# A change to a kernel

A Trainium2 kernel in raw Bass. Each change is traced through the code before it is run; then its result is given, and at the end why.

## The inputs

From the reference program:

~~~python
D_MODEL = 1024
BATCH = 1
SEQ = 256
DEPTH = 1
MOBA_HEADS = 8
MOBA_HEAD_DIM = 64
MOBA_BLOCK = 256
MOBA_TOPK = 3
MOBA_Q_CHUNK = 32
GLA_HEADS = 4
GLA_DK = D_MODEL // 2 // GLA_HEADS
GLA_DV = D_MODEL // GLA_HEADS
GLA_GATE_RANK = 16
GLA_GATE_TAU = 16.0
GLA_CHUNK = 64
T5_BUCKETS = 32
T5_MAX_DIST = 128
D_FF = 4 * D_MODEL
EPS = 1e-6
MOBA_WIDTH = MOBA_HEADS * MOBA_HEAD_DIM
GLA_K_WIDTH = GLA_HEADS * GLA_DK
GLA_V_WIDTH = GLA_HEADS * GLA_DV
IN_SPLIT_SIZES = (MOBA_WIDTH, MOBA_WIDTH, MOBA_WIDTH,
                  GLA_K_WIDTH, GLA_K_WIDTH, GLA_V_WIDTH, GLA_GATE_RANK, GLA_V_WIDTH,
                  D_MODEL, D_MODEL)
IN_SPLIT_POINTS = tuple(sum(IN_SPLIT_SIZES[:i + 1]) for i in range(len(IN_SPLIT_SIZES) - 1))
D_IN = sum(IN_SPLIT_SIZES)
DEPTH_2 = 2
N_EVEN = (DEPTH_2 + 1) // 2
N_ODD = DEPTH_2 // 2
RMS_EPS = 1e-6
LN_EPS = 1e-5
W_A = D_MODEL
CONV_K = 31
A_GROUPS = 8
H_B = 4
DQK_B = D_MODEL // (2 * H_B)
DV_B = D_MODEL // H_B
W_B = H_B * DV_B
def setup_inputs(seed=0):
    out = dict(first_inputs(seed))
    for name, value in second_inputs(seed + 1).items():
        if name != "x":
            out[name + "_2"] = value
    return out
def setup_inputs(seed=0):
    import zlib
    import numpy as np
    out = dict(_drawn_inputs(seed))
    spreads = {}
    factors = {'moba_q_norm_g': 5.94,
     'moba_k_norm_g': 7.471,
     'even_conv_b_2': 3.439,
     'even_gn_b_2': 6.295,
     'even_hn_g_2': 2.911,
     'odd_g_q_2': 8.0,
     'odd_g_kv_2': 4.124}
    for name, (base, spread) in spreads.items():
        noise = np.random.default_rng([zlib.crc32(name.encode()), seed]).standard_normal(out[name].shape)
        drawn = base * np.exp(spread * noise) if base else spread * noise
        out[name] = jnp.asarray(drawn.astype(out[name].dtype))
    for name, factor in factors.items():
        out[name] = (out[name] * factor).astype(out[name].dtype)
    return out
~~~

## The kernel

This version passes the check below. Parts that the changes do not touch are left out, as marked.

~~~python
import math
from contextlib import ExitStack
import concourse.bass as bass
from concourse import mybir
F32 = mybir.dt.float32
F32R = mybir.dt.float32r
I32 = mybir.dt.int32
ALU = mybir.AluOpType
ACT = mybir.ActivationFunctionType
AX = mybir.AxisListType
P = 128
TOK = 256
NT = TOK // P
# ... lines 14 to 35 left out
def program(nc, A, out):
    ctx = ExitStack()
    with ctx:
        def sb(name, shape, dt=F32, c=ctx):
            return c.enter_context(nc.sbuf_tensor(name, shape, dt))
        sems = {}
        def sem(name):
            if name not in sems:
                sems[name] = ctx.enter_context(nc.semaphore(name))
            return sems[name]
        w_in, e_in, o_in = A["w_in"][0], A["even_w_in_2"][0], A["odd_w_in_2"][0]
        CH, UN, CI = [], [], {}
# ... lines 48 to 71 left out
        for name, n0 in [("gq", 1536), ("gk", 2048), ("gv0", 2560), ("gv1", 3072),
# ... lines 73 to 75 left out
        for n in range(2):
            chunk(f"bm{n}", A["w_branch_moba"][0], 512 * n, 512, 4, "ym")
            chunk(f"bg{n}", A["w_branch_gla"][0], 512 * n, 512, 8, "yg")
        for part in (range(0, 4), range(4, 8)):
            for n in range(2):
                chunk(f"wo{n}", A["w_out"][0], 512 * n, 512, 8, "mix", part)
        for n in range(8):
            chunk(f"up{n}", A["w_up"][0], 512 * n, 512, 8, "n2")
        for n in range(2):
            chunk(f"dn{n}", A["w_down"][0], 512 * n, 512, 32, "u")
        if STAGES >= 2:
# ... lines 87 to 90 left out
            for part in (range(8, 16), range(0, 8)):
                for n in range(2):
                    chunk(f"ey{n}", A["even_w_out_2"][0], 512 * n, 512, 16, "ey", part)
        if STAGES >= 3:
            ukv, uq = A["odd_w_ukv_2"][0], A["odd_w_uq_2"][0]
# ... lines 96 to 110 left out
            chunk("ofd", A["odd_w_fd_2"][0], 0, 512, 4, "fr")
            for part in (range(8, 12), range(0, 8)):
                for n in range(2):
                    chunk(f"oy{n}", A["odd_w_out_2"][0], 512 * n, 512, 12, "oy", part)
# ... lines 115 to 119 left out
        AUX += [("glT",), ("qk0", 0), ("qk0", 1)] + [("qk1", p, i) for i in range(2) for p in range(2)]
# ... lines 121 to 152 left out
        ident, zeros = sb("ident", [P, P]), sb("zeros", [P, P])
# ... lines 154 to 161 left out
        acc = [ctx.enter_context(nc.psum_tensor(f"acc{i}", [P, 512], F32)) for i in range(4)]
# ... lines 163 to 166 left out
        c1 = ExitStack()
        t5x = sb("t5x", [33, 8], c=c1)
        t5p = sb("t5p", [33, 2, 8], F32R, c=c1)
# ... lines 170 to 173 left out
        B0, B1 = sb("B0", [P, 8, P], c=c1), sb("B1", [P, 8, TOK], c=c1)
        QKN = sb("QKN", [P, 2, NT, 512], c=c1)
        QKT = sb("QKT", [P, 2, 4, TOK], c=c1)
        PR = sb("PR", [P, 8 * 384], c=c1)
        PT = sb("PT", [P, 24, P], c=c1)
        MV = sb("MV", [P, NT, 512], c=c1)
        GQK = sb("GQK", [P, 2, NT, 512], c=c1)
        c1t = ExitStack()
        GAH, GAL = [sb(f"GA{i}", [P, NT, 4, P], F32R, c=c1t) for i in range(2)]
        GVL = sb("GVL", [P, NT, D], F32R, c=c1t)
# ... lines 184 to 192 stand in the diff
        gst = sb("gst", [P, NT, 4], c=c1)
        c1.close()
        def flat(ap):
            while len(ap.shape) > 2:
                ap = ap.rearrange("p a b -> p (a b)") if len(ap.shape) == 3 else \
                    ap.rearrange("p a b c -> p (a b c)") if len(ap.shape) == 4 else \
                    ap.rearrange("p a b c d -> p (a b c d)")
            return ap
# ... lines 201 to 204 left out
        onehot = flat(GQK[0:33, 0, 0:1])
# ... lines 206 to 212 left out
        PTQ = PT[:, :].rearrange("p (q b) k -> p q b k", b=3)
# ... lines 214 to 222 left out
        if STAGES >= 2:
# ... lines 224 to 278 left out
            TAP_ROWS = [slice(32 * g, 32 * g + 31) for g in range(3)]
# ... lines 280 to 336 left out
        def bank(key):
            return aux[PLACE[key] % 4]
# ... lines 339 to 341 left out
        def aux_free(ins, key):
            ins.then_inc(sem(f"aux_free{PLACE[key] % 4}"), 1)
# ... lines 344 to 346 left out
        def aux_done(e, key):
# ... lines 348 to 351 left out
            e.wait_ge(sem(f"aux_free{i % 4}"), i // 4 + 1)
        def acc_wait(e, c, t):
            if t == 0:
                e.wait_ge(sem("tile0_done"), CI[c] + 1)
            else:
                e.wait_ge(sem("units_used"), CH[CI[c]]["units"][-1] + 1)
# ... lines 358 to 363 left out
        def joined_bank(e, n, m):
            if m < 2:
                acc_wait(e, f"up{n}", m)
                return acc[2 * (CI[f"up{n}"] % 2) + m]
            aux_wait(e, ("up", n, m - 2))
            return bank(("up", n, m - 2))
# ... lines 370 to 415 left out
        def halves(key):
            return bank(key)[:, :].rearrange("p (k t) -> p k t", k=2)
        X_BEFORE = (1, 2, 4)
        OUT_PARTS = ((slice(0, 512), slice(512, 1024)), (slice(0, 512), slice(512, 832), slice(832, 1024)))
        block = ctx.enter_context(nc.Block())
        @block.sync
        def _(sp):
            def load_input(n):
                cs = (slice(0, P), slice(P, 2 * P), slice(2 * P, 512), slice(512, 1024))[n]
                sp.dma_start(H[:, :, cs], A["x"][0].rearrange("(t p) d -> p t d", p=P)[:, :, cs]
                             ).then_inc(sem(f"x_in{n}"), 16)
            load_input(0)
            for u, (w, k, nk, n0, nn) in enumerate(UN):
# ... lines 429 to 432 left out
                dst = raw[slot(u)][:, 0:nk * nn]
                if len(w.shape) == 2:
                    dst = dst.rearrange("p (k n) -> p k n", k=nk)
                    src = w[k * P:(k + nk) * P, n0:n0 + nn].rearrange("(k p) n -> p k n", p=P)
                else:
                    d = w.shape[2]
                    dst = dst.rearrange("p (k h d) -> p k h d", k=nk, d=d)
                    for i in range(nk - 1):
                        sp.dma_start(dst[:, i], w[(k + i) * P:(k + i + 1) * P, n0 // d:(n0 + nn) // d]
                                     ).then_inc(sem(f"raw_in{slot(u)}"), 16)
                    dst, src = dst[:, nk - 1], w[(k + nk - 1) * P:(k + nk) * P, n0 // d:(n0 + nn) // d]
                sp.dma_start(dst, src).then_inc(sem(f"raw_in{slot(u)}"), 16)
# ... lines 445 to 450 left out
        def _(pool):
            chain = Chain(pool, "pool_chain")
            pool.memset(n1g_in[:, :], 0.0).then_inc(sem("n1g_zero"), 1)
            pool.memset(vec_in[:, :], 0.0).then_inc(sem("vec_zero"), 1)
            chain(pool.memset(ident[:, :], 0.0))
            pool.affine_select(out=ident[:, :], in_=ident[:, :], compare_op=ALU.not_equal, fill=1.0, base=0,
                               pattern=[[-1, P]], channel_multiplier=1).then_inc(sem("ident"), 1)
            pool.wait_ge(sem("vec_zero"), 1)
# ... lines 459 to 470 stand in the diff
            pool.wait_ge(sem("t5_in"), 32)
            pool.tensor_copy(ONEHOT, onehot).then_inc(sem("onehot"), 1)
            aux_done(pool, ("bias",))
            pool.dma_start(A["skew"][:, 0], bias_rows).then_inc(sem("bias_out"), 16)
            pool.wait_ge(sem("bias_out"), 16)
            for a in range(2):
                src = bass.AP(tensor=A["skew"].tensor, offset=A["skew"].offset + 512 * P * a,
# ... lines 478 to 483 left out
            if STAGES >= 2:
# ... lines 485 to 487 left out
                rows = A["dft_s"].rearrange("n (a c) -> n a c", a=2)
                pool.memset(TAPS, 0.0)
                chain(pool.memset(FW, 0.0))
                for g in range(3):
                    pool.dma_start(SOB[TAP_ROWS[g], 0, :], A["even_conv_w_2"][0]).then_inc(sem("wcv_in"), 16)
                    pool.dma_start(SOB[TAP_ROWS[g], 1, 0:256].rearrange("p (a c) -> p a c", a=2), rows[0:31, :, 0:P]
                                   ).then_inc(sem("wcv_in"), 16)
                for j, (p0, r0, n) in enumerate(F_ROWS):
                    pool.dma_start(FT[p0:p0 + n, j].rearrange("p (a c) -> p a c", a=2), rows[r0:r0 + n, :, 0:P]).then_inc(sem("ft_in"), 16)
                odd = A["dft_s"].rearrange("(f two) (a c) -> f two a c", two=2, a=2)
# ... lines 498 to 501 left out
                pool.dma_start(gbias[:, :], A["even_b_gate_2"][0].partition_broadcast(P)).then_inc(sem("gbias_in"), 16)
                pool.dma_start(cvb[:, :], A["even_conv_b_2"][0].partition_broadcast(P)).then_inc(sem("cvb_in"), 16)
                for n in range(2):
                    aux_done(pool, ("ws", n))
                    cs = slice(512 * n, 512 * n + 512)
# ... lines 507 to 509 left out
                pool.dma_start(gng[:, :], A["even_gn_g_2"][0].partition_broadcast(P)).then_inc(sem("gn_in"), 16)
                pool.dma_start(gnb[:, :], A["even_gn_b_2"][0].partition_broadcast(P)).then_inc(sem("gn_in"), 16)
                def swap_halves(n):
                    for b in BLOCK_ORDER:
                        aux_done(pool, ("fx", n, b))
                        for a in range(2):
                            own, other = slice(64 * a, 64 * a + 64), slice(64 - 64 * a, 128 - 64 * a)
# ... lines 517 to 519 left out
                pool.dma_start(A["skew"][0, 0:4], flat(RM)).then_inc(sem("rm_out"), 16)
                pool.wait_ge(sem("rm_out"), 16)
                rows = bass.AP(tensor=A["skew"].tensor, offset=A["skew"].offset, ap=[[0, P], [512, 4], [1, 512]])
                pool.dma_start(MB.rearrange("p h d t -> p h (d t)"), rows).then_inc(sem("mb_in"), 16)
# ... lines 524 to 532 left out
                pool.dma_start(post_g, A["even_g_post_2"][0].partition_broadcast(P)).then_inc(sem("post_in"), 16)
            if STAGES >= 3:
                pool.wait_ge(sem("h_out"), 4)
                pool.dma_start(pos_i[:, :], A["positions_2"][0].rearrange("(t p) -> p t", p=P),
                               allow_slow_non_contiguous=True).then_inc(sem("pos_in"), 16)
                pool.dma_start(invf[:, :], A["inv_freq"].partition_broadcast(P)).then_inc(sem("pos_in"), 16)
                pool.dma_start(dft_s[:, :], A["dft_s"].rearrange("(t p) n -> p t n", p=P)).then_inc(sem("dft_in"), 16)
                pool.dma_start(dft_c[:, :], A["dft_c"].rearrange("a p n -> p a n")).then_inc(sem("dft_in"), 16)
                pool.dma_start(post2[:, :], A["odd_g_post_2"][0].partition_broadcast(P)).then_inc(sem("post_in"), 16)
        @block.scalar
        def _(act):
# ... lines 544 to 550 left out
            def pump(c, ahead=SPLIT - 1):
                last = min(CH[CI[c]]["units"][-1] + ahead, len(UN) - 1)
                while at[0] <= last:
                    u = at[0]
                    act.wait_ge(sem(f"raw_in{slot(u)}"), 16 * loads_by(u))
                    if u >= SPLIT:
                        act.wait_ge(sem("units_used"), u - SPLIT + 1)
                    act.activation(w_view(whi[u % SPLIT], u), w_view(raw[slot(u)], u), ACT.Copy
                                   ).then_inc(sem("hi_done"), 1)
                    at[0] += 1
# ... lines 561 to 581 left out
            def rms(i, t):
                return stat[:, 2 * i + t:2 * i + t + 1]
            TABLES = {ACT.Sigmoid: "sigmoid_and_others", ACT.Silu: "silu_and_others"}
            def copy_out(c, dst, t, func=ACT.Copy, scale=1.0):
                if func in TABLES:
                    use(TABLES[func])
                acc_wait(act, c, t)
                acc_free(act.activation(dst, acc_of(c, t), func, scale=scale), c)
            act.wait_ge(sem("n1g_zero"), 1)
            act.dma_start(n1g_in[0:8, :], A["norm1_g"][0].rearrange("(r c) -> r c", c=P)).then_inc(sem("n1g_in"), 16)
            use("natural_log_exp_and_others")
            act.wait_ge(sem("vec_zero"), 1)
            for name, key in VEC_LOADS[1::2]:
                r, n = VEC_ROWS[name]
                act.dma_start(vec_in[r:r + n, :], A[key][0].rearrange("(r c) -> r c", c=P)).then_inc(sem("vec_in"), 16)
            for name, key in (("mq", "moba_q_norm_g"), ("mk", "moba_k_norm_g")):
                r = VEC_ROWS[name][0]
                for i in range(2):
                    act.dma_start(vec_in[r:r + 1, 64 * i:64 * i + 64], A[key]).then_inc(sem("vec_in"), 16)
# ... lines 601 to 603 left out
            for k in range(2):
                aux_wait(act, ("n1a", k))
                act.activation(a_hi[:, k], bank(("n1a", k))[:, 0:TOK], ACT.Copy, scale=n1g[:, k:k + 1]
# ... lines 607 to 618 left out
            for w, c in enumerate(("mq", "mk")):
                pump(c)
                for t in range(NT):
                    acc_wait(act, c, t)
                    act.activation(QKN[:, w, t], acc_of(c, t), ACT.Square, scale=rms(0, t)).then_inc(sem("q_square"), 1)
# ... lines 624 to 626 left out
            for t in range(NT):
                copy_out("mv", MV[:, t], t, scale=rms(0, t))
            pump("glow")
            act.wait_ge(sem("gl_zero"), 1)
            for t in range(NT):
                acc_wait(act, "glow", t)
                act.activation(GV[:, t, 768:1024], acc_of("glow", t)[:, 0:256], ACT.Copy, scale=rms(0, t))
                acc_free(act.activation(gl[:, t].rearrange("p (a r) -> p a r", a=2)[:, :, 0:16],
                                        acc_of("glow", t)[:, 256:272].unsqueeze(1).to_broadcast([P, 2, 16]),
                                        ACT.Copy, scale=rms(0, t)), "glow")
            pump("gq")
# ... lines 638 to 644 stand in the diff
                    ins = act.activation(PX[:, h], PX[:, h], ACT.Exp, bias=pst[:, 0, t, h:h + 1],
# ... lines 646 to 655 stand in the diff
                for i in range(2):
                    ins = act.activation(T1[:, 2 * j + i], halves(("gz", j))[:, i], ACT.Abs,
                                         bias=gain("gbias", 2 * j + i))
                chain(ins)
                act.activation(T1[:, 2 * j:2 * j + 2], T1[:, 2 * j:2 * j + 2], ACT.Exp, scale=-1.0
# ... lines 661 to 666 stand in the diff
            act.wait_ge(sem("g_border"), 2)
            act.activation(T2, T2, ACT.Exp, scale=1.0 / 16).then_inc(sem("g_exp"), 1)
            act.activation(T4, T3, ACT.Exp, scale=-1.0 / 16).then_inc(sem("g_exp"), 1)
            def probabilities_out(n0, n1):
                for i in range(n0, n1):
                    q0 = TURNED_Q[i]
                    if i < 2:
                        dst, src = PTQ[:, q0:q0 + 4, 0, ::-1], bank(("pt", i))[:, :].rearrange("p (q k) -> p q k", q=4)
                    else:
                        dst, src = PTQ[:, q0:q0 + 2, 1:3, ::-1], bank(("pt", i))[:, :].rearrange("p (q b k) -> p q b k", q=2, b=2)
                    aux_wait(act, ("pt", i))
                    aux_free(act.activation(dst, src, ACT.Copy), ("pt", i))
            probabilities_out(0, 2)
            pump("gv0")
            for t in range(NT):
                copy_out("gv0", GV[:, t, 0:512], t, scale=rms(0, t))
# ... lines 683 to 686 left out
            for t in range(NT):
                copy_out("gv1", GV[:, t, 512:768], t, scale=rms(0, t))
            for t in range(NT):
                aux_wait(act, ("ga", t))
                aux_free(act.activation(flat(GA[:, t]), bank(("ga", t))[:, :], ACT.Copy), ("ga", t))
            aux_wait(act, ("ga", 2))
            act.activation(flat(GXH), bank(("ga", 2))[:, :], ACT.Copy).then_inc(sem("gx_hi"), 1)
# ... lines 694 to 697 left out
            for n in range(2):
# ... lines 699 to 703 left out
                for t in range(NT):
                    copy_out(f"go{n}", SGO[:, t, 512 * n:512 * n + 512], t, ACT.Silu, rms(0, t))
            for t in range(NT):
                for i in range(2):
                    aux_wait(act, ("o", t, i))
                    aux_free(act.activation(OG[:, t, 512 * i:512 * i + 512], bank(("o", t, i))[:, :], ACT.Copy),
# ... lines 710 to 717 left out
            for w, c in enumerate(("gm", "gg")):
                for n in range(2):
                    pump(f"{c}{n}")
                    for t in range(NT):
                        copy_out(f"{c}{n}", SG[:, w, t, 512 * n:512 * n + 512], t, ACT.Sigmoid, rms(0, t))
# ... lines 723 to 738 left out
            for n in range(9):
                if n < 8:
                    pump(f"up{n}")
                    for b in range(2 if n == 0 else 0):
                        copy_out("up0", RL[:, 0, b], b, ACT.Relu)
# ... lines 744 to 754 left out
            if STAGES >= 2:
# ... lines 756 to 759 left out
                for n in range(2):
                    key, cs = ("ws", n), slice(512 * n, 512 * n + 512)
                    aux_wait(act, key)
                    act.activation(WS[0:64, 0, cs], bank(key)[0:64, :], ACT.Copy, scale=64.0)
                    act.activation(SOB[64:128, 0, cs], bank(key)[64:128, :], ACT.Copy, scale=64.0)
                    aux_free(act.activation(WS[64:128, 1, cs], bank(key)[64:128, :], ACT.Copy, scale=-64.0), key)
            pump("dn1", 3)
            if STAGES >= 2:
                def squares(c, i, n, t):
                    acc_wait(act, f"{c}{n}", t)
                    act.activation(junk[:, 512 * t:512 * t + 512], acc_of(f"{c}{n}", t), ACT.Square,
                                   accum_out=ystat[:, i, t, n:n + 1]).then_inc(sem("y_squared"), 1)
                    if t == 1 or n == 1:
                        act.wait_ge(sem("y_squared"), 4 * i + 2 * n + t + 1)
# ... lines 774 to 791 left out
                for t in range(NT):
                    copy_out("ea0", AV[:, t, 0:512], t, scale=rms(2, t))
                pump("eg")
                for t in range(NT):
                    acc_wait(act, "eg", t)
                    act.activation(EZB[:, t], acc_of("eg", t)[:, 0:256], ACT.Copy, scale=rms(2, t)
# ... lines 798 to 801 left out
                chain(act.activation(flat(RX), bank(("gat", 1))[0:4, :], ACT.Abs))
                chain(act.activation(flat(RX), flat(RX), ACT.Exp, scale=-1.0))
                act.activation(flat(RX), flat(RX), ACT.Ln, bias=epsc[0:4, 2:3]).then_inc(sem("eg_ln"), 1)
                for t in range(NT):
                    copy_out("eb0", ETMP[:, t], t, ACT.Sigmoid, rms(2, t))
                pump("ea1")
                def middle_rows(n):
                    cs = slice(512 * n, 512 * n + 512)
                    if n == 1:
                        aux_wait(act, ("fx", 0, 1))
                    for t, own, other in ((0, slice(0, 64), slice(64, P)), (1, slice(64, P), slice(0, 64))):
# ... lines 813 to 817 left out
                def channels_out(c, w):
                    for b in range(2):
                        acc_wait(act, c, b)
# ... lines 821 to 890 left out
                def values_hi(n):
                    for t in range(NT):
                        acc_wait(act, f"ev{n}", t)
                        act.activation(EVH[:, t, 2 * n:2 * n + 2, 0:256], acc_of(f"ev{n}", t).rearrange("p (h v) -> p h v", h=2),
                                       ACT.Copy, scale=rms(2, t)).then_inc(sem("ev_hi"), 1)
# ... lines 896 to 945 left out
            if STAGES >= 3:
# ... lines 947 to 963 left out
                for w, (c, n) in enumerate((("oq", 384), ("okv", 256))):
# ... lines 965 to 971 left out
                    for t in range(NT):
                        acc_wait(act, c, t)
# ... lines 974 to 988 left out
                for t in range(NT):
                    acc_wait(act, "of", t)
                    act.activation(FXH[:, t], acc_of("of", t), ACT.Copy, scale=rms(3, t)).then_inc(sem("fx_hi"), 1)
# ... lines 992 to 1000 left out
                def heads_turned(c, dst, h0, scale):
                    pump(c)
                    for b in range(2):
                        acc_wait(act, c, b)
# ... lines 1005 to 1028 left out
                for t in range(NT):
                    copy_out("oqr", XN[:, t, 512:1024], t)
# ... lines 1031 to 1035 left out
                for j in range(4):
                    aux_wait(act, ("qrT", j))
                    aux_free(act.activation(QRT[:, 2 * j:2 * j + 2], halves(("qrT", j)), ACT.Copy), ("qrT", j))
                pump("ofd")
                use("natural_log_exp_and_others")
                def exponentials(h):
# ... lines 1042 to 1046 left out
                    aux_free(ins, ("os", h))
                def turned(h):
                    aux_wait(act, ("opt", h))
                    aux_free(act.activation(flat(OPT[h % 3]), bank(("opt", h))[:, :], ACT.Copy), ("opt", h))
# ... lines 1051 to 1062 left out
                pump("oy1")
                use("natural_log_exp_and_others")
                for t in range(NT):
                    acc_wait(act, "oy0", t)
                    act.activation(junk[:, 512 * t:512 * t + 512], acc_of("oy0", t), ACT.Square,
                                   accum_out=ystat[:, 1, t, 0:1]).then_inc(sem("y_squared"), 1)
                act.wait_ge(sem("y_squared"), 6)
                chain(act.activation(ystat[:, 1, :, 0], ystat[:, 1, :, 0], ACT.Identity, scale=1.0 / D,
                                     bias=epsc[:, 0:1]))
                for t in range(NT):
                    acc_wait(act, "oy1", t)
                    act.activation(junk[:, 512 * t:512 * t + 512], acc_of("oy1", t), ACT.Square,
                                   accum_out=ystat[:, 1, t, 1:2]).then_inc(sem("y_squared"), 1)
                    act.wait_ge(sem("y_squared"), 7 + t)
# ... lines 1077 to 1083 left out
        def _(dve):
            chain = Chain(dve, "dve_chain")
            at = [0]
            def pump(c, ahead=SPLIT - 1, between=None):
                last = min(CH[CI[c]]["units"][-1] + ahead, len(UN) - 1)
                while at[0] <= last:
                    u = at[0]
                    at[0] += 1
                    if u not in BY_POOL:
                        lo_part(dve, u).then_inc(sem("lo_done"), 1)
                        if between:
                            between()
            def split_lo(name, ks, g=None):
                for j in range(ks[0] // 2, (ks[-1] + 2) // 2):
# ... lines 1098 to 1107 left out
                    aux_free(ins, key)
            def rms(i, t):
                return stat[:, 2 * i + t:2 * i + t + 1]
            def add_to_h(c, n, t):
                acc_wait(dve, c, t)
# ... lines 1113 to 1118 left out
            dve.memset(gl[:, :, :], 0.0).then_inc(sem("gl_zero"), 1)
# ... lines 1120 to 1122 left out
            aux_free(dve.tensor_copy(n1g[:, :], bank(("n1g",))[:, 0:8]), ("n1g",))
            pump("mq", -7)
            for k in range(2):
# ... lines 1126 to 1128 left out
                aux_free(dve.scalar_tensor_tensor(out=a_lo[:, k], in0=bank(key)[:, 0:TOK], scalar=n1g[:, k:k + 1],
# ... lines 1130 to 1138 left out
            for w, c in enumerate(("mq", "mk")):
                pump(c)
                if w == 0:
                    aux_wait(dve, ("vec",))
                    aux_free(dve.tensor_copy(vec[:, :], bank(("vec",))[:, 0:P]), ("vec",))
# ... lines 1144 to 1146 left out
                else:
                    aux_wait(dve, ("bias",))
                    dve.wait_ge(sem("rstd"), 1)
                    aux_free(dve.tensor_copy(bias_rows, bank(("bias",))[0:8, :]), ("bias",))
# ... lines 1151 to 1155 left out
                for t in range(NT):
                    acc_free(dve.scalar_tensor_tensor(out=QKN[:, w, t].rearrange("p (h d) -> p h d", h=8),
                                                      in0=acc_of(c, t).rearrange("p (h d) -> p h d", h=8),
                                                      scalar=rms(0, t),
# ... lines 1160 to 1162 left out
            for w in range(2):
                for j in range(2):
                    key = ("qkT", w, j)
                    aux_wait(dve, key)
                    dst = QKT[:, w, 2 * j:2 * j + 2].rearrange("p k (t q) -> p (k t) q", t=2)
                    src = bank(key)[:, :].rearrange("p (k q) -> p k q", k=4)
                    aux_free(dve.tensor_scalar(dst[:, :, ::-1] if w == 0 else dst, src, gain(("mq", "mk")[w], 0),
                                               (0.125, 1.0)[w], ALU.mult, ALU.mult), key)
            pump("gq")
            dve.wait_ge(sem("bias_in"), 32)
            for p in range(2):
                key = ("qk0", p)
                aux_wait(dve, key)
                aux_free(dve.tensor_tensor(P0[:, 4 * p:4 * p + 4], bank(key)[:, :].rearrange("p (h s) -> p h s", h=4),
                                           B1[:, 4 * p:4 * p + 4, P:TOK], ALU.add), key)
            aux_done(dve, ("qk0", 1))
# ... lines 1179 to 1184 stand in the diff
                    aux_wait(dve, key)
                    aux_free(dve.tensor_tensor(P1[:, hs], halves(key), B1[:, hs], ALU.add), key)
            for i in range(2):
                for p in range(2):
                    aux_done(dve, ("qk1", p, i))
            dve.tensor_reduce(pst[:, 0, 1], P1, AX.X, ALU.max, negate=True).then_inc(sem("p_max"), 1)
            def normalise(t, PX, n):
                dve.wait_ge(sem("p_exp"), t + 1)
# ... lines 1193 to 1199 stand in the diff
            pump("gk")
            for j in range(2):
                dve.wait_ge(sem("gz_abs"), j + 1)
                for i in range(2):
                    ins = dve.tensor_scalar(T2[:, 2 * j + i], halves(("gz", j))[:, i], gain("gbias", 2 * j + i), 0.0,
                                            ALU.add, ALU.min)
                aux_free(ins, ("gz", j))
            for j in range(2):
# ... lines 1208 to 1222 left out
            for j in range(2):
                hs = slice(2 * j, 2 * j + 2)
# ... lines 1225 to 1227 left out
                aux_free(dve.scalar_tensor_tensor(out=BQ[:, hs], in0=halves(("gqT", j))[:, :, P:TOK], scalar=128.0 ** -0.5,
                                                  in1=T2[:, hs, P:TOK], op0=ALU.mult, op1=ALU.mult), ("gqT", j))
            dve.wait_ge(sem("g_exp"), 2)
            for j in range(2):
                hs = slice(2 * j, 2 * j + 2)
                aux_wait(dve, ("gkT", j))
                dve.tensor_tensor(KI[:, hs], halves(("gkT", j)), T4[:, hs], ALU.mult)
                aux_free(dve.tensor_tensor(BK[:, hs], halves(("gkT", j))[:, :, 0:P], T2[:, hs, 0:P], ALU.mult), ("gkT", j))
# ... lines 1236 to 1240 left out
            aux_free(dve.tensor_tensor(flat(GXL), bank(("ga", 2))[:, :], flat(GXH).bitcast(F32), ALU.subtract), ("ga", 2))
# ... lines 1242 to 1254 left out
            for t in range(NT):
                for h in range(4):
                    hs = slice(256 * h, 256 * h + 256)
# ... lines 1258 to 1265 left out
            for n in range(2):
                cs = slice(512 * n, 512 * n + 512)
                pump(f"bm{n}")
                for t in range(NT):
                    acc_done(dve, f"gm{n}", t)
                    acc_wait(dve, f"bm{n}", t)
# ... lines 1272 to 1275 left out
                for t in range(NT):
                    acc_done(dve, f"gg{n}", t)
                    acc_wait(dve, f"bg{n}", t)
# ... lines 1279 to 1293 left out
            for n in range(9):
                if n < 8:
# ... lines 1296 to 1298 left out
                    for m in (2, 3, 0, 1) if n else ():
# ... lines 1300 to 1305 left out
                        else:
                            aux_free(ins, ("up", n, m - 2))
# ... lines 1308 to 1320 left out
            for n in range(2):
# ... lines 1322 to 1324 left out
                for t in range(NT):
                    hs = H[:, t, 512 * n:512 * n + 512]
                    acc_wait(dve, f"dn{n}", t)
# ... lines 1328 to 1336 left out
            if STAGES >= 2:
# ... lines 1338 to 1346 left out
                for t in range(NT):
                    acc_wait(dve, "eg", t)
# ... lines 1349 to 1542 left out
                def times_gain(c, n, i, g, tmp):
                    if n == 0:
                        dve.wait_ge(sem("post_in"), 16 * (i + 1))
                    for t in range(NT):
                        dve.wait_ge(sem("y_squared"), 4 * i + 2 * n + t + 1)
# ... lines 1548 to 1561 left out
                def add_tile(t):
                    dve.wait_ge(sem("y_squared"), 3 + t)
# ... lines 1564 to 1571 left out
            if STAGES >= 3:
                def tile_lo(t, js):
                    ts = slice(P * t, P * t + P)
                    for j in js:
# ... lines 1576 to 1583 left out
                        aux_free(ins, key)
# ... lines 1585 to 1613 left out
                def rotate(dst, src, t, n):
# ... lines 1615 to 1622 left out
                    dve.tensor_tensor(dst[:, :, 0:32], a, b, ALU.subtract)
                    chain(dve.tensor_tensor(dst[:, :, 32:64], c, d, ALU.add))
# ... lines 1625 to 1633 left out
                for t in range(NT):
                    dve.wait_ge(sem("fx_hi"), t + 1)
                    acc_free(dve.scalar_tensor_tensor(out=FXL[:, t], in0=acc_of("of", t), scalar=rms(3, t),
# ... lines 1637 to 1641 left out
                def values(n):
                    pump(f"ov{n}", 3 - n)
                    for t in range(NT):
                        acc_wait(dve, f"ov{n}", t)
# ... lines 1646 to 1650 left out
                chain(dve.tensor_copy(KRH[:, :], bank(("krT",))[:, 0:TOK]))
                aux_free(dve.tensor_tensor(KRL[0:64, :], bank(("krT",))[0:64, 0:TOK], KRH[0:64, :].bitcast(F32),
# ... lines 1653 to 1655 left out
                for j in range(2):
                    gs = slice(2 * j, 2 * j + 2)
# ... lines 1658 to 1661 left out
                for j in range(2):
# ... lines 1663 to 1667 left out
                    aux_free(ins, key)
                def heads_lo(c, i, hi, lo, h0, scale):
                    for b in range(2):
                        hs = slice(h0 + 2 * b, h0 + 2 * b + 2)
# ... lines 1672 to 1696 left out
                for t in range(NT):
                    acc_done(dve, "ozd", t)
                    acc_wait(dve, "ofd", t)
# ... lines 1700 to 1703 left out
                def heads_out(p):
                    key = ("opv", p)
                    aux_wait(dve, key)
                    for h in (2 * p, 2 * p + 1):
                        for t in range(NT):
                            b = bank(key)[:, :].rearrange("p (h t d) -> p h t d", h=2, t=2)[:, h % 2, t]
# ... lines 1710 to 1712 left out
                    aux_free(ins, key)
# ... lines 1714 to 1722 left out
                chain(dve.reciprocal(orec[:, 7], osum[:, 7]))
                heads_out(2)
                split_lo("yd", range(4))
                heads_out(3)
                split_lo("yc", range(6))
                pump("oy0", -2)
                split_lo("yc", range(6, 8))
                pump("oy0")
# ... lines 1731 to 1737 stand in the diff
                        acc_done(dve, f"oy{n}", t)
                    for cs in OUT_PARTS[t]:
                        dve.scalar_tensor_tensor(out=H[:, t, cs], in0=YTMP2[:, t, cs], scalar=yrms[:, 1, t:t + 1],
                                                 in1=H[:, t, cs], op0=ALU.mult, op1=ALU.add).then_inc(sem("h_out"), 1)
        @block.tensor
        def _(pe):
            done = [0]
            def product(c, n0=0, n1=None, tiles=range(NT)):
                i, ch = CI[c], CH[CI[c]]
                if i >= 2 and n0 == 0:
                    pe.wait_ge(sem(f"acc_free{i % 2}"), 2 * (i // 2))
                seen = None
                for u in ch["units"][n0:n1]:
                    if tiles[-1] == 1:
                        assert u == done[0]
                        done[0] += 1
                    _, k0, nk, _, nn = UN[u]
                    lo_wait(pe, u)
                    hi = w_view(whi[u % SPLIT], u).rearrange("p (k n) -> p k n", k=nk)
                    lo = w_view(wlo[u % SPLIT], u).rearrange("p (k n) -> p k n", k=nk)
                    for t in tiles:
                        for k in range(nk):
                            ah, al, key = act_tile(ch["acts"], k0 + k)
                            if key[0] == "on":
                                key = ("on", t, key[1])
                            if (t == 0 or key[0] == "on") and key != seen:
                                aux_done(pe, key)
                                seen = key
                            ts = slice(t * P, t * P + P)
                            first = u == ch["units"][0] and k == 0
                            last = u == ch["units"][-1] and k == nk - 1
                            pe.matmul(acc_of(c, t), ah[:, ts], hi[:, k], start=first, stop=False)
                            pe.matmul(acc_of(c, t), ah[:, ts], lo[:, k], start=False, stop=False)
                            ins = pe.matmul(acc_of(c, t), al[:, ts], hi[:, k], start=False, stop=last)
                        if t == 0 and u == ch["units"][-1]:
                            ins.then_inc(sem("tile0_done"), 1)
                        if t == 1:
                            ins.then_inc(sem("units_used"), 1)
            def product_heads(c):
# ... lines 1777 to 1780 left out
                for j, u in enumerate(ch["units"]):
# ... lines 1782 to 1787 left out
                    for m in range(nn // P):
                        h, cs = nn // P * j + m, slice(P * m, P * m + P)
# ... lines 1790 to 1794 left out
                                ins.then_inc(sem("tile0_done"), 1)
# ... lines 1796 to 1798 left out
            def product_turned(c, n0=0, n1=None):
# ... lines 1800 to 1802 left out
                for u in ch["units"][n0:n1]:
# ... lines 1804 to 1810 left out
                    for m in range(4):
                        cs = slice(P * m, P * m + P)
# ... lines 1813 to 1820 left out
                            ins.then_inc(sem("tile0_done"), 1)
                    ins.then_inc(sem("units_used"), 1)
            def product_joined(n):
# ... lines 1824 to 1826 left out
                dst = [acc[2 * (i % 2)], acc[2 * (i % 2) + 1]] + [take(("up", n, j)) for j in range(2)]
                for u in ch["units"]:
# ... lines 1829 to 1834 left out
                    for m in (2, 3, 0, 1):
                        cs = slice(P * m, P * m + P)
                        for k in range(nk):
                            pe.matmul(dst[m][:, :].rearrange("p (a t) -> p a t", a=2), hi[:, k, cs], a_both[:, :, k0 + k],
                                      start=k0 + k == 0, stop=False, skip_group_check=True)
                            ins = pe.matmul(dst[m][:, 0:TOK], lo[:, k, cs], a_hi[:, k0 + k], start=False, stop=k0 + k == 7,
                                            skip_group_check=True)
                        if u == ch["units"][-1] and m == 0:
                            ins.then_inc(sem("tile0_done"), 1)
                        elif u == ch["units"][-1] and m >= 2:
                            give(ins, ("up", n, m - 2))
                    ins.then_inc(sem("units_used"), 1)
            order = [0]
            def take(key):
                assert AUX[order[0]] == key, (AUX[order[0]], key)
                i = order[0]
                order[0] += 1
                if i >= 4:
                    pe.wait_ge(sem(f"aux_free{i % 4}"), i // 4)
                return aux[i % 4]
            def give(ins, key):
                ins.then_inc(sem(f"aux_ready{PLACE[key] % 4}"), 1)
            def idle_turns(b, n):
                for _ in range(n):
                    pe.transpose(b[:, 0:P], ident[:, :], ident[:, :])
            def turn(name, ks, src, first=None):
                for j in range(ks[0] // 2, (ks[-1] + 2) // 2):
                    key = ("tr", name, j)
                    b = take(key)
                    if first and 2 * j == ks[0]:
                        first(b)
                    for i in range(min(2, ks[-1] + 1 - 2 * j)):
                        for t in range(NT):
                            ins = pe.transpose(b[:, TOK * i + P * t:TOK * i + P * t + P], src(2 * j + i, t), ident[:, :])
                    give(ins, key)
# ... lines 1870 to 1874 left out
            pe.wait_ge(sem("ident"), 1)
            idle_turns(acc[3], 5)
            pe.wait_ge(sem("n1g_in"), 16)
            b = take(("n1g",))
            give(pe.transpose(b[:, 0:P], n1g_in[:, :], ident[:, :]), ("n1g",))
            idle_turns(acc[3], 1)
            for k in range(2):
                pe.wait_ge(sem(f"x_in{k}"), 16)
                b = take(("n1a", k))
                for t in range(NT):
                    ins = pe.transpose(b[:, P * t:P * t + P], H[:, t, P * k:P * k + P], ident[:, :])
                give(ins, ("n1a", k))
# ... lines 1887 to 1896 left out
            b = take(("vec",))
            give(pe.transpose(b[:, 0:P], vec_in[:, :], ident[:, :]), ("vec",))
            product("mk")
            pe.wait_ge(sem("t5_split"), 1)
            b = take(("bias",))
            pe.wait_ge(sem("onehot"), 1)
            pe.matmul(b[0:8, :], t5p[:, 0], ONEHOT, start=True, stop=False)
            give(pe.matmul(b[0:8, :], t5p[:, 1], ONEHOT, start=False, stop=True), ("bias",))
            product("mv")
            for w, c in enumerate(("mq", "mk")):
                for t in range(NT):
                    acc_done(pe, c, t)
                for j in range(2):
                    b = take(("qkT", w, j))
                    for i in range(2):
                        for t in range(NT):
                            k = 2 * j + i
                            ins = pe.transpose(b[:, TOK * i + P * t:TOK * i + P * t + P],
                                               QKN[:, w, t, P * k:P * k + P], ident[:, :])
                    give(ins, ("qkT", w, j))
            product("glow")
            product("gq")
            for t in range(NT):
# ... lines 1920 to 1926 stand in the diff
                    aux_done(pe, ("qkT", w, j))
            def logits(out_ap, p, hp, t, ns):
                rows = slice(64 * p, 64 * p + 64)
                return pe.matmul(out_ap, QKT[rows, 0, hp, P * t:P * t + P], QKT[rows, 1, hp, 0:ns],
                                 start=True, stop=True)
            dst = [take(("qk0", p)) for p in range(2)]
            for hp in range(4):
# ... lines 1934 to 1961 stand in the diff
                    b = take(("pt", i))
                    pe.wait_ge(sem("p_normed"), 1 if i < 2 else 2)
                    q0 = TURNED_Q[i]
                    for r in range(4):
                        src = P0[:, q0 + r] if i < 2 else P1[:, q0 + r // 2, P * (r % 2):P * (r % 2) + P]
                        ins = pe.transpose(b[:, P * r:P * r + P], src, ident[:, :])
                    give(ins, ("pt", i))
            turn_probabilities(0, 2)
            for w, c in enumerate(("gq", "gk")):
                for t in range(NT):
                    acc_done(pe, c, t)
                for j in range(2):
                    b = take((c + "T", j))
                    for i in range(2):
                        for t in range(NT):
                            k = 2 * j + i
                            ins = pe.transpose(b[:, TOK * i + P * t:TOK * i + P * t + P],
                                               GQK[:, w, t, P * k:P * k + P], ident[:, :])
                    give(ins, (c + "T", j))
# ... lines 1981 to 1984 left out
            for j in range(2):
                key = ("tr", "ym", j)
                b = take(key)
# ... lines 1988 to 1996 left out
                give(ins, key)
            for key in (("gqT", 0), ("gqT", 1), ("gkT", 0), ("gkT", 1)):
                aux_done(pe, key)
            for t in range(NT):
                b = take(("ga", t))
# ... lines 2002 to 2004 left out
                give(ins, ("ga", t))
            b = take(("ga", 2))
            for h in range(4):
                ins = pe.matmul(b[:, P * h:P * h + P], BK[:, h], BQ[:, h], start=True, stop=True)
            give(ins, ("ga", 2))
# ... lines 2010 to 2013 left out
            for t in range(NT):
                pe.wait_ge(sem("ga_lo"), t + 1)
                for i in range(2):
                    b = take(("o", t, i))
                    for h in (2 * i, 2 * i + 1):
                        for u in range(t + 1):
                            o, vs = b[:, TOK * (h % 2):TOK * (h % 2) + TOK], slice(256 * h, 256 * h + 256)
# ... lines 2021 to 2024 left out
                    give(ins, ("o", t, i))
# ... lines 2026 to 2057 left out
            if STAGES >= 2:
                pe.wait_ge(sem("taps_lo"), 2)
                for n in range(2):
                    b = take(("ws", n))
                    give(pe.matmul(b[:, :], fw[:, :], taps[:, 512 * n:512 * n + 512], start=True, stop=True), ("ws", n))
# ... lines 2063 to 2068 left out
            if STAGES >= 2:
# ... lines 2070 to 2077 left out
                for k in range(2):
                    b = take(("gat", k))
                    for d in range(2):
                        for t in range(NT):
                            ins = pe.transpose(b[0:4, TOK * d + P * t:TOK * d + P * t + P], gates[:, t, k, d], ident[:, :])
                    give(ins, ("gat", k))
                product("ea1")
                def transformed(n):
                    for b in BLOCK_ORDER:
                        dst = take(("fx", n, b))
# ... lines 2088 to 2091 left out
                        give(pe.matmul(dst[:, :], FT[:, b, 1::2], block_rows(b, n), start=True, stop=True), ("fx", n, b))
                def convolved(n):
                    pe.wait_ge(sem("filtered"), 3 * n + 3)
                    dst = [take(("cvT", n, t)) for t in range(NT)]
                    for t in range(NT):
                        pe.matmul(dst[t][:, :], FI[:, 3 * t], spectrum(2 * t, 0), start=True, stop=False,
                                  skip_group_check=True)
                    ins = [pe.matmul(dst[t][c:c + 64, :], FI[:, 1 + t, c:c + 64], spectrum(1, 0), start=False, stop=True,
                                     skip_group_check=True) for t, c in ((0, 64), (1, 0))]
                    for t in range(NT):
                        give(ins[t], ("cvT", n, t))
# ... lines 2103 to 2105 left out
                b = take(("mcol",))
# ... lines 2107 to 2316 left out
def kernel(**inputs):
# ... lines 2318 to 2323 left out
    A = {name: nc.dram_tensor("in_" + name, a.shape, mybir.dt.from_np(a.dtype), kind="ExternalInput").ap()
         for name, a in arrays.items()}
    A["skew"] = nc.dram_tensor("skew", (8, P, 512), F32, kind="Internal").ap()
# ... lines 2327 to 2330 left out
~~~

## The check

Each version is built for the chip and then run in the instruction-level simulator with its race detector on. The run must end, and the outputs must be finite and agree with the reference within bounds. A version can fail by a data race, a semaphore race, a deadlock, NaN or inf, wrong values, a read of memory that it has not written, or a refusal by the build. The simulator fills memory that was never written with NaN and refuses most reads of bytes that still belong to an earlier tile. The race detector takes semaphore waits and drains, with what follows from them, as order. Queue order serves between TensorE's matmuls and transposes, except in the row-tile case below; on another engine it does not order a compute instruction's write after an earlier compute instruction's read, whatever the distance. It also counts as data races, when nothing orders them, two engines on one PSUM bank and 32-partition quadrant, reads included; two matmuls from different row tiles of one tiling mode into one bank and quadrant; and two Pool instructions in which different Q7 cores both read or both write the same 16 partitions, the cores being counted from each operand's start partition. A wait on an engine's compute instruction covers its earlier compute instructions. Most reads of SBUF or PSUM bytes last written under another tensor's name are refused, padding included.

## Change 1, to the kernel above

~~~diff
--- before.py
+++ after.py
@@ -184,9 +184,9 @@
         c1t.close()
         T = sb("T", [P, 4, 4, TOK], c=c1)
         rmask = sb("rmask", [P, 4 * TOK], c=c1)
-        gl = sb("gl", [P, NT, 64], c=c1)
-        glT = sb("glT", [64, TOK], c=c1)
-        gup = sb("gup", [48, 512], c=c1)
+        gl = sb("gl", [P, NT, P], c=c1)
+        glT = sb("glT", [P, TOK], c=c1)
+        gup = sb("gup", [P, 512], c=c1)
         bl = sb("bl", [P, 4, 4], c=c1)
         qst = sb("qst", [P, 2, NT, 8], c=c1)
         pst = sb("pst", [P, 3, NT, 8], c=c1)
@@ -459,12 +459,14 @@
             chain(pool.memset(t5x[:, :], NEG))
             pool.wait_ge(sem("ident"), 1)
             pool.tensor_copy(ident_r[:, :], ident[:, :]).then_inc(sem("ident_r"), 1)
+            pool.memset(gup[:, :], 0.0).then_inc(sem("gup_zero"), 1)
             pool.wait_ge(sem("x_in2"), 16)
             pool.dma_start(t5x[0:32, :], A["t5_bias"]).then_inc(sem("t5_in"), 16)
             pool.dma_start(onehot, A["onehot"]).then_inc(sem("t5_in"), 16)
+            pool.wait_ge(sem("gup_zero"), 1)
             for a in range(2):
                 cs = slice(256 * a, 256 * a + 256)
-                pool.dma_start(gup[32 * a:32 * a + 16, cs], A["gla_gate_up"][0][:, cs]).then_inc(sem("gup_in"), 16)
+                pool.dma_start(gup[64 * a:64 * a + 16, cs], A["gla_gate_up"][0][:, cs]).then_inc(sem("gup_in"), 16)
             for name, key in VEC_LOADS[0::2]:
                 r, n = VEC_ROWS[name]
                 pool.dma_start(vec_in[r:r + n, :], A[key][0].rearrange("(r c) -> r c", c=P)).then_inc(sem("vec_in_pool"), 16)
@@ -638,7 +640,7 @@
             for t in range(NT):
                 copy_out("gq", GQK[:, 0, t], t, scale=rms(0, t))
             aux_wait(act, ("glT",))
-            aux_free(act.activation(glT[:, :], bank(("glT",))[0:64, 0:TOK], ACT.Copy), ("glT",))
+            aux_free(act.activation(glT[:, :], bank(("glT",))[:, 0:TOK], ACT.Copy), ("glT",))
             for t, PX in enumerate((P0, P1)):
                 act.wait_ge(sem("p_max"), t + 1)
                 for h in range(8):
@@ -646,10 +648,7 @@
                                          accum_out=pst[:, 1, t, h:h + 1])
                 ins.then_inc(sem("p_exp"), 1)
                 if t == 0:
-                    pump("gk", 1)
-            pump("gk")
-            for t in range(NT):
-                copy_out("gk", GQK[:, 1, t], t, scale=rms(0, t))
+                    pump("gk", 2)
             aux_done(act, ("vec",))
             for j in range(2):
                 aux_wait(act, ("gz", j))
@@ -661,6 +660,9 @@
                                ).then_inc(sem("gz_abs"), 1)
             act.wait_ge(sem("gz_abs"), 2)
             act.activation(T1, T1, ACT.Ln, bias=epsc[:, 2:3]).then_inc(sem("gz_ln"), 1)
+            pump("gk")
+            for t in range(NT):
+                copy_out("gk", GQK[:, 1, t], t, scale=rms(0, t))
             pump("gv0", 3)
             act.wait_ge(sem("g_cum"), 1)
             act.activation(T1, T3, ACT.Exp, scale=1.0 / 16)
@@ -1179,6 +1181,8 @@
             aux_done(dve, ("qk0", 0))
             dve.tensor_reduce(pst[:, 0, 0], P0, AX.X, ALU.max, negate=True).then_inc(sem("p_max"), 1)
             for i in range(2):
+                if i == 1:
+                    pump("gk", 1)
                 for p in range(2):
                     key = ("qk1", p, i)
                     hs = slice(4 * p + 2 * i, 4 * p + 2 * i + 2)
@@ -1193,7 +1197,6 @@
                 chain(dve.reciprocal(pst[:, 2, t], pst[:, 1, t]))
                 dve.tensor_tensor(PX, PX, pst[:, 2, t].unsqueeze(2).to_broadcast([P, 8, n]), ALU.mult
                                   ).then_inc(sem("p_normed"), 1)
-            pump("gk", 1)
             normalise(0, P0, P)
             pump("gk", 2)
             normalise(1, P1, TOK)
@@ -1731,7 +1734,7 @@
                 times_gain("oy", 0, 1, post2, YTMP2)
                 pump("oy1")
                 for t in range(NT):
-                    dve.wait_ge(sem("y_squared"), 7 + t)
+                    acc_wait(dve, "oy1", t)
                     acc_free(dve.tensor_tensor(YTMP2[:, t, 512:1024], acc_of("oy1", t), post2[:, 512:1024], ALU.mult), "oy1")
                     dve.wait_ge(sem("y_rstd"), 3 + t)
                     for n in range(2):
@@ -1920,7 +1923,7 @@
                 acc_done(pe, "glow", t)
             b = take(("glT",))
             for t in range(NT):
-                ins = pe.transpose(b[0:64, P * t:P * t + P], gl[:, t], ident[:, :])
+                ins = pe.transpose(b[:, P * t:P * t + P], gl[:, t], ident[:, :])
             give(ins, ("glT",))
             for w in range(2):
                 for j in range(2):
@@ -1934,28 +1937,26 @@
                 ins = [logits(dst[p][:, P * hp:P * hp + P], p, hp, 0, P) for p in range(2)]
             for p in range(2):
                 give(ins[p], ("qk0", p))
-            dst = [take(("qk1", p, 0)) for p in range(2)]
-            for r in range(2):
-                ins = [logits(dst[p][:, TOK * r:TOK * r + TOK], p, r, 1, TOK) for p in range(2)]
-            for p in range(2):
-                give(ins[p], ("qk1", p, 0))
-            for p in range(2):
-                b = take(("qk1", p, 1))
+            for i in range(2):
+                dst = [take(("qk1", p, i)) for p in range(2)]
                 for r in range(2):
-                    last = logits(b[:, TOK * r:TOK * r + TOK], p, 2 + r, 1, TOK)
-                give(last, ("qk1", p, 1))
-            product("gk")
+                    ins = [logits(dst[p][:, TOK * r:TOK * r + TOK], p, 2 * i + r, 1, TOK) for p in range(2)]
+                for p in range(2):
+                    give(ins[p], ("qk1", p, i))
+                if i == 0:
+                    product("gk", 0, 2)
             aux_done(pe, ("glT",))
             pe.wait_ge(sem("gup_in"), 32)
             dst = [take(("gz", j)) for j in range(2)]
             for i in range(2):
                 ins = []
                 for j in range(2):
-                    rows, h = slice(32 * j, 32 * j + 16), 2 * j + i
+                    rows, h = slice(64 * j, 64 * j + 64), 2 * j + i
                     ins.append(pe.matmul(dst[j][:, TOK * i:TOK * i + TOK], gup[rows, P * h:P * h + P], glT[rows, :],
                                          start=True, stop=True))
             for j in range(2):
                 give(ins[j], ("gz", j))
+            product("gk", 2, 4)
             product("gv0")
             def turn_probabilities(n0, n1):
                 for i in range(n0, n1):
~~~

### Trace

1. The hunks, in order.
- Shapes: `gl` [128,2,64] to [128,2,128], `glT` [64,256] to [128,256], `gup` [48,512] to [128,512].
- Pool: new memset of `gup`, new semaphore `gup_zero`, DMA rows `32a` to `64a`.
- ScalarE: the `glT` copy reads all 128 partitions of its aux bank.
- ScalarE: `pump("gk", 1)` becomes `pump("gk", 2)`; the `gk` pump and copies leave this place.
- ScalarE: they return after the `gz_ln` activation.
- VectorE: `pump("gk", 1)` is added before the `qk1` trip i=1.
- VectorE: `pump("gk", 1)` before `normalise(0, ...)` is removed.
- VectorE: the wait `y_squared >= 7 + t` becomes `acc_wait(dve, "oy1", t)`.
- TensorE: the `gl` transpose writes 128 partitions.
- TensorE: `qk1` becomes one loop; `product("gk")` splits into units 0:2 and 2:4; the `gz` rows become 64-row slices.

2. Layout of `gl`. The unchanged writer is `gl[:, t].rearrange("p (a r) -> p a r", a=2)[:, :, 0:16]`. With 128 columns r is 64, so the 16 values land in columns 0:16 and 64:80. `dve.memset(gl[:, :, :], 0.0)` covers the new shape, and ScalarE waits on `gl_zero` before writing. The transpose takes a [128,128] input into `b[:, 128t:128t+128]`, so t=0 and t=1 fill columns 0:256 on all 128 partitions. The copy reads `[:, 0:TOK]`, exactly those bytes, after `aux_wait(act, ("glT",))`. `glT` then holds data in rows 0:16 and 64:80 and zeros elsewhere.

3. Is `gup` written in full before it is read? The memset writes all [128,512] under the name `gup` and increments `gup_zero` once. `pool.wait_ge(sem("gup_zero"), 1)` stands before both DMAs, which write `gup[0:16, 0:256]` and `gup[64:80, 256:512]`. TensorE waits `gup_in >= 32`, the full count of both, and so follows the memset as well. The Pool neighbours are the `ident_r` copy before it and the later `ONEHOT` copy; neither is printed as touching `gup`, and the memset starts at partition 0, so each Q7 core writes its own 16 partitions.

4. The `gz` matmuls by hand. i=0: j=0 has h=0, rows 0:64, columns 0:128; j=1 has h=2, rows 64:128, columns 256:384. i=1: h=1, columns 128:256; h=3, columns 384:512. Each meets the loaded block for its half, and the 48 extra rows contribute zero times zero. Both operands start at partition 0 or 64, a legal tile row. Row tile j writes only `dst[j]`, two consecutive `take` results and so two banks. Any earlier 64-row `logits` write from the other row tile into the same aux bank would be ordered by the `aux_free{i % 4}` wait in `take`.

5. Space. `gl` grows from 512 to 1024 bytes per partition; `glT` (1024) and `gup` (2048) keep their row size. Growth is 512 bytes, and the total cannot be formed because allocations are left out.

6. The `qk1` loop. The `take` order stays (0,0), (1,0), (0,1), (1,1), matching `[("qk1", p, i) for i in range(2) for p in range(2)]`. For i=1 the heads are hp = 2 and 3, written at columns 0:256 and 256:512, as before. Row tile p writes only `dst[p]`, and `give(ins[p], ...)` sits on the last matmul into that bank.

7. Can the split of `gk` deadlock? Let L be the last `gq` unit and the `gk` units L+1 to L+4; the unit count and `SPLIT` are in lines left out. `product("gk", 0, 2)` needs the hi and lo parts of L+1 and L+2. `pump("gq")` on both engines reaches L+SPLIT−1, which covers them if SPLIT is at least 3. VectorE's `pump("gk", 1)` reaches L+5, ScalarE's `pump("gk", 2)` reaches L+6 and there waits `units_used >= u - SPLIT + 1`. That needs TensorE to finish unit L+6−SPLIT. With SPLIT at least 4 this is L+2 or earlier, done before the `qk1` i=1 takes. With a smaller SPLIT, ScalarE would block before `gz` until TensorE has finished a later unit. The printed lines do not fix SPLIT, so this stays undecided. The moved `gk` copies come after `gz_ln` and wait on `product("gk", 2, 4)`, which is issued after the `gz` matmuls; `product("gv0")` uses the other parity of `acc`. The `done[0]` assertion sees units in order: 0:2, 2:4, then `gv0`. The `gk` accumulation stays in its `acc` banks, while the matmuls between use aux banks, so its written-bits survive.

8. The `oy1` wait. `acc_of` is not printed; `joined_bank` shows the mapping `acc[2 * (CI % 2) + m]`, one [128,512] fp32 bank per tile. ScalarE runs `acc_wait(act, "oy1", t)`, then the Square of `acc_of("oy1", t)` with `.then_inc(sem("y_squared"), 1)`, then waits `y_squared >= 7 + t`. The counts agree: four increments from stage 2, 5 and 6 from `oy0`, 7 and 8 from `oy1`. In the old code VectorE waited for 7 + t before reading, which put its read after ScalarE's read of that bank.

9. After the change, t=0. VectorE waits `tile0_done >= CI["oy1"] + 1`, the same condition ScalarE waits on. It then reads `acc_of("oy1", 0)` on all 128 partitions. Does anything earlier order it after the Square? `times_gain("oy", 0, 1, ...)` waits `y_squared >= 4*1 + 0 + t + 1`, that is 5 and 6, the `oy0` squares only. `pump("oy1")` concerns weight parts, which ScalarE issues in its own `pump("oy1")` before the squares. `y_rstd >= 3` comes after the read. In the other direction, ScalarE's waits before its Square are `y_squared >= 6`, its chain, and `acc_wait`; none names VectorE's read, whose increment goes to `acc_free`. Two engines therefore read one bank and all four quadrants with no order.

10. t=1. Both engines wait on `units_used` for the last `oy1` unit. VectorE has passed `y_rstd >= 3`, whose increments are in lines left out; by its value it belongs to tile 0. The tile 0 pair already stands without this trip. The Trainium skill, "PSUM — Partial Sum Buffer", states that two engines on one bank and quadrant collide, a ScalarE read with a VectorE read included, and the check counts such a pair as a data race.

11. Other effects of that hunk. The removed line was one wait. The values read are complete, since `acc_wait` follows the last matmul into the bank, and `y_squared` is still awaited on ScalarE at 7 and 8.

12. Weighing. The layout, initialisation and row-tile changes close on printed lines. The space growth and the pump depth rest on unseen constants and are only possible faults, though they would come earlier. The unordered ScalarE and VectorE reads of `acc_of("oy1", 0)` depend on no schedule, because the detector looks at waits and none links them. The run is expected to reach the last stage and be stopped there by a PSUM bank conflict, reported as a data race.

Verdict before the run: it fails with a data race (chance of passing: 4 in 100).

### Result

The version failed with a data race.

~~~text
PsumBankConflict: PSUM bank conflict (core 0): Activation READ(acc0) and the earlier DVE READ(acc0) both use PSUM bank 0, partitions 0-31, and nothing orders them: the earlier instruction is DVE instruction #815 and engine Activation is only synchronized with DVE instructions through #812.
Prior Instruction I-3976 : DVE TensorTensor wait:S[tile0_done]>=63 out=[dt.float32@KN_set+512:[[2048, 128], [1, 512]]] in=[dt.float32@acc0_set:[[512, 128], [1, 512]], dt.float32@post2_set+512:[[1024, 128], [1, 512]]] op=AluOpType.mult  update:S[acc_free0]++1
Current Instruction I-2345 : ACT Activation wait:S[tile0_done]>=63 out=[dt.float32@junk_set:[[1024, 128], [1, 512]], dt.float32@ystat_set+5:[[8, 128], [1, 1]]] in=[dt.float32@acc0_set:[[512, 128], [1, 512]], 0, 1, 0] func=ActivationFunctionType.Square  update:S[y_squared]++1
~~~

## Trying a fix

Steps 8 to 10 found it: both instructions wait `tile0_done` >= 63 and read `acc0`, ScalarE's Square and VectorE's multiply #815, while ScalarE is synchronized only through #812. The repair puts VectorE's read after the Square again, which `y_squared` at 7 + t does for both tiles.

~~~diff
--- before.py
+++ after.py
@@ -1735,5 +1735,5 @@
                 pump("oy1")
                 for t in range(NT):
-                    acc_wait(dve, "oy1", t)
+                    dve.wait_ge(sem("y_squared"), 7 + t)
                     acc_free(dve.tensor_tensor(YTMP2[:, t, 512:1024], acc_of("oy1", t), post2[:, 512:1024], ALU.mult), "oy1")
                     dve.wait_ge(sem("y_rstd"), 3 + t)
~~~

The wait at 7 + t follows the Square of the same tile, which itself follows the last matmul into that bank, so both reads are ordered and the values are complete. No count or space changes. The run reached the last stage, so the space, pump depth and `gz` changes have held up to there. What remains is an output mismatch or a late fault hidden by this one, and neither looks likely. Chance of passing: 93 in 100.

The patched version passed the check.

The run confirms that ordering VectorE's `oy1` read behind the Square of the same tile cures the fault for both tiles; the patched version was not run on a chip. It gives up this hunk of the change, and with it the overlap of the two reads, which share a bank and so may not overlap. The other hunks passed together; none was tested alone.

## Why change 1 failed

The rule that decides comes from the check: two engines on one PSUM bank and 32-partition quadrant need an order, reads included. Before the change, the wait `y_squared >= 7 + t` supplied it, and it still covered the matmuls, since the Square itself follows `acc_wait(act, "oy1", t)`.

A chip would be exposed too: the Trainium skill, "PSUM — Partial Sum Buffer", reports, from trn2 measurements, a `PSUM_COLLISION` error and mostly wrong read data when such reads overlap; this kernel on a chip is not run.

The trace in hindsight. Steps 9 and 10 decided it, and they hold.

Step 8 inferred the bank mapping from `joined_bank`, since `acc_of` is left out; the message confirms `acc0` for tile 0. Step 10 inferred the owner of `y_rstd >= 3` from its value, and the t=1 pair was not reported. Steps 5 and 7 rested on unseen allocations and `SPLIT`. The patched version keeps those hunks, so in the build and the simulator the 512 bytes fit and the split of `gk` does not deadlock.

To carry over. When a wait before a PSUM read is changed from another engine's completion semaphore to the producer's, check whether that other engine reads the same bank and quadrant. A TensorE semaphore that releases two readers does not order them against each other; some other wait or drain has to.
